# A change to a kernel

A Trainium2 kernel in raw Bass. Each change is traced through the code before it is run; then its result is given, and at the end why.

## The inputs

From the reference program:

~~~python
D_MODEL = 2048
BATCH = 1
SEQ = 256
DEPTH = 1
SGU_WIDTH = D_MODEL // 2
SGU_CHUNK = 128
SGU_GROUPS = 8
SGU_GROUP_DIM = SGU_WIDTH // SGU_GROUPS
HY_WIDTH = D_MODEL // 2
HY_ORDER = 2
HY_SHORT = 3
HY_EMB = 33
HY_BANDS = (HY_EMB - 1) // 2
HY_FILTER_HIDDEN = 64
HY_DIRS = 2
HY_DECAY_TARGET = 1e-2
HY_FAST_DECAY = 0.3
HY_SLOW_DECAY = 1.5
HY_FILTER_INIT_SCALE = 0.05
N_BRANCHES = 2
D_FF = 4 * D_MODEL
IN_WIDTH = 2 * SGU_WIDTH + (HY_ORDER + 1) * HY_WIDTH + N_BRANCHES * D_MODEL
N_MOD = 6
DEEPNORM_ALPHA = (2.0 * DEPTH) ** 0.25
DEEPNORM_BETA = (8.0 * DEPTH) ** -0.25
LN_EPS = 1e-5
DEPTH_2 = 2
PLE_DIM = 256
POOL_EXPAND = 2
E_POOL = POOL_EXPAND * D_MODEL
POOL_WINDOWS = (2, 4, 8, 16)
N_POOL_GROUPS = len(POOL_WINDOWS)
G_POOL = E_POOL // N_POOL_GROUPS
N_HEADS = D_MODEL // 128
Q_RANK = 512
KV_RANK = 512
NOPE_DIM = 128
ROPE_DIM = 64
V_DIM = 128
QK_DIM = NOPE_DIM + ROPE_DIM
E_MLA = N_HEADS * V_DIM
ROPE_THETA = 10000.0
Q_BLOCK = 128
NEG_INF = -1e30
def setup_inputs(seed=0):
    out = dict(first_inputs(seed))
    for name, value in second_inputs(seed + 1).items():
        if name != "x":
            out[name + "_2"] = value
    return out
def setup_inputs(seed=0):
    import zlib
    import numpy as np
    out = dict(_drawn_inputs(seed))
    spreads = {}
    factors = {'b_ada': 4.589,
     'b_in': 8.0,
     'sgu_ln_g': 8.0,
     'sgu_ln_b': 8.0,
     'sgu_b': 8.0,
     'hy_conv_b': 8.0,
     'hy_w1': 5.372,
     'hy_b1': 8.0,
     'hy_w2': 4.528,
     'hy_b2': 8.0,
     'hy_freq': 8.0,
     'hy_w3': 4.513,
     'b_o': 4.278,
     'b_m1': 8.0,
     'b_m2': 3.976,
     'post_norm_2': 2.74,
     'pool_scale_2': 3.306,
     'mla_q_norm_2': 5.577,
     'mla_kv_norm_2': 3.804,
     'ple_norm_2': 23.172}
    for name, (base, spread) in spreads.items():
        noise = np.random.default_rng([zlib.crc32(name.encode()), seed]).standard_normal(out[name].shape)
        drawn = base * np.exp(spread * noise) if base else spread * noise
        out[name] = __import__('jax').numpy.asarray(drawn.astype(out[name].dtype))
    for name, factor in factors.items():
        out[name] = (out[name] * factor).astype(out[name].dtype)
    return out
~~~

## The kernel

This version passes the check below. Parts that the changes do not touch are left out, as marked.

~~~python
from contextlib import ExitStack
import math
import numpy as np
import concourse.bass as bass
from concourse import mybir
from concourse.alu_op_type import AluOpType as ALU
F32 = mybir.dt.float32
F32R = mybir.dt.float32r
I32 = mybir.dt.int32
ACT = mybir.ActivationFunctionType
AX = mybir.AxisListType
ds = bass.ds
P = 128
S = 256
D = 2048
KT = D // P
W1 = D // 2
FF = 4 * D
CH = 512
# ... lines 20 to 26 left out
NOPE, ROPE, VD = 128, 64, 128
# ... lines 28 to 30 left out
HID = 64
# ... lines 32 to 38 left out
def tables():
# ... lines 40 to 43 left out
    dft = np.stack([cos_tf, -sin_tf, (cos_tf / S).T, (-sin_tf / S).T])
# ... lines 45 to 49 left out
    deltas = np.abs(np.linspace(math.log(1e-2) / 1.5, math.log(1e-2) / 0.3, W1))[None, :]
    window = np.exp(-lin * deltas)
# ... lines 52 to 57 left out
    freq = (10000.0 ** (-np.arange(0, ROPE, 2, dtype=np.float32) / ROPE))[None, :]
    return {
        "k_dft": dft.astype(f32), "k_feats": feats.astype(f32), "k_window": window.astype(f32),
        "k_pool": pool.astype(f32), "k_freq": freq.astype(f32), "k_ident": np.eye(P, dtype=f32),
# ... lines 62 to 64 left out
STREAM = [
    ("first", 1, [("aaaaaawwaa", "")] * 4),
# ... lines 67 to 76 left out
class Stage:
    def __init__(self, kinds, first, rounds, chunks):
        self.first, self.rounds, self.chunks = first, rounds, chunks
# ... lines 80 to 93 left out
    def load(self, i, j):
        return self._line(lambda r: self.first + r * self.length + j, i)
    def before(self, kind, i, j):
        return self._line(lambda r: self.kinds[:self.first + r * self.length + j].count(kind), i)
    def slot(self, j):
        return (self.first + j) % SLOTS
    def landed(self, i, j):
        def parts(n):
            return sum(2 if m < FIRST_LOADS and self.kinds[m] == "a" else 1 for m in range(n % SLOTS, n + 1, SLOTS))
        return self._line(lambda r: 16 * parts(self.first + r * self.length + j), i)
    def freed(self, kind, i, j):
        return self._line(lambda r: self.kinds[:max(self.first + r * self.length + j - SLOTS + 1, 0)].count(kind),
                          i, at_least=True)
    def half(self, i, j):
        return self._line(lambda r: 2 * self.kinds[:self.first + r * self.length + j].count("w"), i)
    def half_slot(self, j, half):
        return (2 * self.kinds[:self.first + j].count("w") + half) % SLOTS
def stages():
    out, kinds = {}, "".join("".join(f + r for f, r in chunks) * n for _, n, chunks in STREAM)
    first = 0
    for name, rounds, chunks in STREAM:
        out[name] = Stage(kinds, first, rounds, chunks)
        first += rounds * out[name].length
# ... lines 117 to 129 left out
def block_kernel(nc, a, out):
    ctx = ExitStack()
    ST = stages()
    def sem(name):
        return ctx.enter_context(nc.semaphore(name))
    ctx.enter_context(nc.sbuf_tensor("slab", [P, 207 * KB // 4], F32))
    def at(name, kb, shape, dt=F32):
        return nc.alloc_sbuf_tensor_at(name, [P, *shape], dt, offset=16512 + int(kb * KB))
    raw = [at(f"raw{i}", 8 * i, [UNIT]) for i in range(SLOTS)]
    w_hi = [at(f"w_hi{i}", 32 + 4 * i, [HALF], F32R) for i in range(SLOTS)]
    w_lo = [at(f"w_lo{i}", 48 + 4 * i, [HALF], F32R) for i in range(SLOTS)]
    res = at("res", 64, [2, D])
    x_hi = at("x_hi", 80, [KT, S], F32R)
    xT = at("xT", 80, [KT, S])
    x_lo = at("x_lo", 96, [KT, S], F32R)
    ya_hi = at("ya_hi", 148, [W1 // P, S], F32R)
    ya_lo = at("ya_lo", 156, [W1 // P, S], F32R)
    acc = [at("ada_acc0", 112, [D]), at("ada_acc1", 120, [D])]
    group_acc = [at(f"group_acc{i}", 112 + 4 * i, [2 * CH]) for i in range(2)]
    dft = at("dft", 128, [4, 2, S])
# ... lines 150 to 155 stand in the diff
    hid_arg = at("hid_arg", 166, [S])
    hid_n = at("hid_n", 167, [S])
    sgu_raw = at("sgu_raw", 168, [8, P])
    h_dif = at("h_dif", 172, [2, CH])
    h_sum = at("h_sum", 176, [2, CH])
    spec_out = [at("spec_out0", 180, [4, CH]), at("spec_out1", 64, [4, CH])]
    vu = at("vu", 140, [2, 2, W1])
    sgu_g = at("sgu_g", 156, [W1])
    sgu_b = at("sgu_b", 160, [W1])
    z_fm = [at(f"z_fm{i}", 176 + 4 * i, [4, S]) for i in range(2)]
    hy = [at(f"hy{i}", 64 + 100 * i, [3, 4, S]) for i in range(2)]
    hy_r = [at(f"hy_r{i}", 64 + 100 * i, [3, 4, S], F32R) for i in range(2)]
    hy_tm = at("hy_tm", 76, [2, CH])
    spec = at("spec", 136, [4, CH])
    prod_re = at("prod_re", 144, [2, CH])
    gate_out = [at("gate_out0", 184, [2, CH]), at("gate_out1", 176, [2, CH])]
    gate_in = [at("gate_in0", 136, [2, 2, CH]), at("gate_in1", 180, [2, 2, CH])]
# ... lines 173 to 241 left out
    freq = at("freq", 189, [ROPE // 2])
# ... lines 243 to 255 left out
    COL = dict(pool_scale=0, q_norm=32, kv_norm=36, sgu_b=40, c=48, ln1_g=64, ln1_b=80, b1=96, b2=97, freq=98, skip=100)
    CONV = dict(z=0, w=24, b=96)
    ps = ctx.enter_context(nc.psum_tensor("ps", [P, 8, CH], F32))
    fm_ps = [ps[:, 4 + 2 * g:6 + 2 * g, :].rearrange("p a (b s) -> p (a b) s", s=S) for g in range(2)]
    xT_ps = [ps[:, 2 + 4 * g:4 + 4 * g, :].rearrange("p a (b s) -> p (a b) s", s=S) for g in range(2)]
    spec_dram = nc.dram_tensor("spec_dram", [2, 2, P, 4 * CH], F32).ap()
    gate_dram = nc.dram_tensor("gate_dram", [S, 2 * D], F32).ap()
    raw_full = [sem(f"raw_full{i}") for i in range(SLOTS)]
    hi_split = sem("hi_split")
    lo_split = sem("lo_split")
    first_done = sem("first_done")
    half_used = sem("half_used")
    ada_added = sem("ada_added")
    acc_zeroed = sem("acc_zeroed")
    acc_ready = [sem(f"acc_ready{i}") for i in range(2)]
    ada_summed = sem("ada_summed")
    mod_ready = sem("mod_ready")
    pair_empty = sem("pair_empty")
    fm_full = sem("fm_full")
    fm_empty = sem("fm_empty")
    fm_hi = sem("fm_hi")
# ... lines 277 to 282 stand in the diff
    vectors_out = sem("vectors_out")
    sgu_wT_out = sem("sgu_wT_out")
    setup_tr = sem("setup_tr")
    rows_zeroed = sem("rows_zeroed")
    ones_set = sem("ones_set")
    c_sig = sem("c_sig")
    cond_ready = sem("cond_ready")
    hid_mm = sem("hid_mm")
    hid_red = sem("hid_red")
# ... lines 292 to 298 stand in the diff
    group_summed = sem("group_summed")
    mod_group = sem("mod_group")
    h_scaled = sem("h_scaled")
    h_hi = sem("h_hi")
    h_lo = sem("h_lo")
    spec_mm = sem("spec_mm")
    spec_copied = sem("spec_copied")
    spec_stored = [sem(f"spec_stored{i}") for i in range(2)]
    bias_full = [sem(f"bias_full{i}") for i in range(2)]
    gelu_done = sem("gelu_done")
    sgu_consts = sem("sgu_consts")
    v_step = sem("v_step")
    s_step = sem("s_step")
    g_step = sem("g_step")
    var_ready = sem("var_ready")
    std_ready = sem("std_ready")
# ... lines 315 to 384 left out
    N_VECTORS = 20
    ADA_COLS = [0, 1, 3, 2, 4, 5]
    ADA_ACC = [0, 1, 1, 0, 1, 0]
    ADA_NTH = [0, 0, 1, 1, 2, 2]
    IN_COLS = ([W1, W1 + CH, 0, CH] + [2 * W1 + W1 * part_n + CH * b for b in range(2) for part_n in range(3)] +
               [5 * W1 + CH * n for n in range(8)])
# ... lines 391 to 409 left out
    def cols(c):
        return slice(c * CH, (c + 1) * CH)
# ... lines 412 to 419 left out
    def _(sync):
# ... lines 421 to 440 left out
        def by_chunk(w, q, col, kts=4, width=CH):
            return w.rearrange("(k p) n -> p k n", p=P)[:, kts * q:kts * (q + 1), ds(col, width)]
        w_ada = a["w_ada"][0].rearrange("(k p) n -> p k n", p=P)
        def ada(n, block_n):
            col = ADA_COLS[block_n] * D
            return w_ada[:, ds(n, 1), col:col + D]
        def load_bias(n, col):
# ... lines 448 to 450 left out
            sync.dma_start(bias_bc[slot][:], a["b_in"][0, col:col + CH].partition_broadcast(P)) \
# ... lines 452 to 455 left out
        st = ST["first"]
# ... lines 457 to 527 left out
        def chunks(st, w, col):
            per = KT // 4
            rounds(sync, st, lambda i: [load(st, i, j, by_chunk(w, j % per, i * (2 * CH) + (j // per) * CH + col))
# ... lines 531 to 573 left out
            sync.dma_start(rows_out[:, t, cols(3)], res[:, t, cols(3)]).then_inc(out_stored, 16)
        sync.wait_ge(out_stored, 80)
    @block.gpsimd
    def _(pool):
        steps = [0]
        def then(ins):
            steps[0] += 1
            ins.then_inc(g_step, 1)
            pool.wait_ge(g_step, steps[0])
        nc.gpsimd.memset(rows_b[:], 0.0).then_inc(rows_zeroed, 1)
        nc.gpsimd.memset(ones[:], 1.0).then_inc(ones_set, 1)
        nc.gpsimd.memset(ones_m[:], 1.0).then_inc(ones_set, 1)
        nc.gpsimd.memset(eps[:, 0:1], RMS_EPS).then_inc(ones_set, 1)
        nc.gpsimd.memset(eps[:, 1:2], LN_EPS).then_inc(ones_set, 1)
        def start_acc(b):
            buf = acc[ADA_ACC[b]]
            nc.gpsimd.memset(buf[:], 0.0).then_inc(acc_zeroed, 1)
# ... lines 591 to 598 stand in the diff
            (sgu_raw[:], a["sgu_w"][0].rearrange("g q p -> q g p")),
# ... lines 600 to 606 stand in the diff
        start_acc(3)
        def load_spec(n):
            b, o = n // 2, n % 2
            pool.dma_start(spec[:].rearrange("p a n -> p (a n)"), spec_dram[o, b]).then_inc(spec_in, 16)
        for slot in range(2):
            pool.wait_ge(spec_stored[slot], 32)
        pool.wait_ge(fm_full, 6)
        load_spec(0)
        pool.wait_ge(mod_ready, 1)
        start_acc(4)
        pool.wait_ge(hy_i, 1)
        load_spec(1)
        pool.wait_ge(fm_full, 7)
        load_spec(2)
        pool.wait_ge(hy_i, 2)
        load_spec(3)
        for i in range(4):
# ... lines 624 to 638 left out
        pool.dma_start(bias_o[:], a["b_o"][0].partition_broadcast(P)).then_inc(bias_o_in, 16)
# ... lines 640 to 644 left out
        def load_ln(c):
            for n, name in enumerate(("ln1_g", "ln1_b", "b_m2")):
                pool.dma_start(lnp[c % 2][:, n], a[name][0, cols(c)].partition_broadcast(P)).then_inc(ln_in[c % 2], 16)
# ... lines 648 to 655 left out
        pool.dma_start(ln2_g[:], a["ln2_g"][0].partition_broadcast(P)).then_inc(ln2_in, 16)
        pool.dma_start(ln2_b[:], a["ln2_b"][0].partition_broadcast(P)).then_inc(ln2_in, 16)
# ... lines 658 to 663 left out
        pool.dma_start(post_g[0][:], a["post_norm_2"][0].partition_broadcast(P)).then_inc(post_in[0], 16)
# ... lines 665 to 670 left out
        pool.dma_start(post_g[1][:], a["post_norm_2"][1].partition_broadcast(P)).then_inc(post_in[1], 16)
    @block.tensor
    def _(pe):
        mm = nc.tensor.matmul
        def products(st, i, j, half, kt, hi, lo, banks, first, last, tiles=(0, 1)):
            slot = st.half_slot(j, half)
            pe.wait_ge(lo_split, st.half(i, j) + half + 1)
            for c in range(2):
                wh, wl = (w[slot][:, c * CH:(c + 1) * CH] for w in (w_hi, w_lo))
                k = kt + c if isinstance(kt, int) else kt[0]
                start, stop = (first and c == 0, last and c == 1) if isinstance(kt, int) else (first, last)
                for t in tiles:
# ... lines 683 to 685 left out
                    mm(bank, xh, wl, start=start, stop=False)
                    mm(bank, xh, wh, start=False, stop=False)
                    ins = mm(bank, xl, wh, start=False, stop=stop)
# ... lines 689 to 742 left out
        def chunk_fm(st, i, c, m):
# ... lines 744 to 746 left out
            for kind in "".join(st.chunks[c]):
                if kind == "w":
                    for half in range(2):
                        slot = st.half_slot(j, half)
                        pe.wait_ge(lo_split, st.half(i, j) + half + 1)
                        for e in range(2):
                            k = kt + e
                            for ct in range(4):
                                wh, wl = (w[slot][:, e * CH + ct * P:e * CH + (ct + 1) * P] for w in (w_hi, w_lo))
                                to = ps[:, 2 * (m % 2) + ct // 2, ct % 2 * S:(ct % 2 + 1) * S]
                                mm(to, wl, x_hi[:, k, :], start=k == 0 and ct % 2 == 0, stop=False,
                                   skip_group_check=True)
                                mm(to, wh, x_hi[:, k, :], start=False, stop=False, skip_group_check=True)
                                ins = mm(to, wh, x_lo[:, k, :], start=False, stop=k == KT - 1,
# ... lines 761 to 764 left out
        def turn(g, src, q, slot=None):
# ... lines 766 to 777 left out
                    ins = nc.tensor.transpose(fm_ps[g % 2][:, k, t * P:(t + 1) * P],
                                              q_tm[:, t, 4 * q + k, 0:VD], ident[:])
            ins.then_inc(fm_full, 1)
        def ada_sum(b, bank):
            pe.wait_ge(ada_added, 16 * (b + 1))
            for k in range(KT):
                ins = mm(ps[:, bank, k:k + 1], acc[ADA_ACC[b]][:, k * P:(k + 1) * P], ones[:, 0:1],
                         start=True, stop=True)
            ins.then_inc(ada_summed, 1)
        pe.wait_ge(ident_in, 16)
        pe.wait_ge(c_in, 16)
        nc.tensor.transpose(ps[:, 4, 0:KT], c_rows[0:KT, :], ident[0:KT, 0:KT]).then_inc(c_turned, 1)
        pe.wait_ge(vectors_in, 16 * N_VECTORS)
        nc.tensor.transpose(ps[:, 5, 0:P], rows_a[:], ident[:])
        nc.tensor.transpose(ps[:, 5, P:2 * P], rows_b[:], ident[:])
        nc.tensor.transpose(ps[:, 5, 3 * P:3 * P + 120], rows_c[0:120, :], ident[0:120, 0:120])
# ... lines 794 to 801 stand in the diff
            for k in range(4):
                for t in range(2):
                    ins = nc.tensor.transpose(xT_ps[q % 2][:, k, t * P:(t + 1) * P],
                                              res[:, t, (4 * q + k) * P:(4 * q + k + 1) * P], ident[:])
            ins.then_inc(fm_full, 1)
# ... lines 807 to 842 stand in the diff
            ins.then_inc(group_summed, 1)
# ... lines 844 to 849 stand in the diff
                pe.wait_ge(sgu_wT_out, 1)
# ... lines 851 to 858 stand in the diff
                    products(st, 0, 10 * q + 6 + c, half, 4 * q + 2 * half, x_hi, x_lo, pair(c),
                             q == 0 and half == 0, q == 3 and half == 1)
        st = ST["in_vu"]
        chunk(st, 0, 0, 2, 2, x_hi, x_lo)
        chunk(st, 0, 1, 3, 3, x_hi, x_lo)
        st = ST["in_h"]
        for i in range(2):
            for c in range(2):
                chunk_fm(st, i, c, 4 + 2 * i + c)
        pe.wait_ge(vn_ready, 2)
        for t in range(2):
            for g in range(8):
                ins = mm(ps[:, 4 + 2 * t + g // 4, (g % 4) * P:(g % 4 + 1) * P], sgu_wT[:, g],
                         vu[:, 0, t, g * P:(g + 1) * P], start=True, stop=True)
            ins.then_inc(sgu_mm, 1)
        st = ST["in_h2"]
# ... lines 875 to 894 left out
        def forward(n):
# ... lines 896 to 900 left out
            for m in range(2):
                for f in range(2):
                    for t in range(2):
                        ins = mm(ps[:, 4 + 2 * m + f, :], dft[:, m, t, f * P:(f + 1) * P], hy_tm[:, t, :],
                                 start=t == 0, stop=t == 1)
            ins.then_inc(hy_f, 1)
        def inverse(n):
            pe.wait_ge(hy_prod, n + 1)
            for ct in range(4):
                for m, part in enumerate((prod_re[:], spec[:, 2:4])):
                    for f in range(2):
                        ins = mm(ps[:, 4 + ct // 2, ct % 2 * S:(ct % 2 + 1) * S], part[:, f, ct * P:(ct + 1) * P],
                                 dft[:, 2 + m, f, :], start=m + f == 0, stop=m + f == 2)
# ... lines 914 to 926 left out
        for i in range(4):
            chunk(st, 0, 2 * i, i * 2 + 18, 0, ya_hi, ya_lo, W1 // P)
            if i == 0:
                pe.wait_ge(fm_lo, 8)
            if i == 1:
                pe.wait_ge(ada_added, 16 * 4)
                pe.wait_ge(fm_empty, 8)
                for n in range(4):
                    ins = mm(ps[:, 4 + n, :], ones_m[:], acc[0][:, n * CH:(n + 1) * CH], start=True, stop=True)
                ins.then_inc(ada_summed, 1)
            chunk(st, 0, 2 * i + 1, i * 2 + 19, 1, yb(1), yb(2), W1 // P)
# ... lines 938 to 985 left out
        for n in range(4):
            ins = mm(ps[:, 4 + n, :], ones_m[:], acc[0][:, n * CH:(n + 1) * CH], start=True, stop=True)
# ... lines 988 to 995 left out
        def pool_turn(g, n_group, c):
# ... lines 997 to 999 left out
            for k in range(4):
                f = slice(k * P, (k + 1) * P)
                m = pool_m[:, ds(n_group, 1)].rearrange("p a t s -> p (a t) s")
                mm(fm_ps[slot][:, k, 0:P], u[:, 0, f], m[:, 0, 0:P], start=True, stop=True)
                mm(fm_ps[slot][:, k, P:S], u[:, 0, f], m[:, 0, P:S], start=True, stop=False)
                ins = mm(fm_ps[slot][:, k, P:S], u[:, 1, f], m[:, 1, P:S], start=False, stop=True)
# ... lines 1006 to 1042 left out
        for layer in range(2):
# ... lines 1044 to 1076 left out
        for half in range(2):
            pe.wait_ge(lo_split, st.half(0, 0) + half + 1)
            slot = st.half_slot(0, half)
            for q in range(8):
# ... lines 1081 to 1083 left out
                mm(bank, wl, x_hi[:, k, :], start=k == 0, stop=False)
                mm(bank, wh, x_hi[:, k, :], start=False, stop=False)
                ins = mm(bank, wh, x_lo[:, k, :], start=False, stop=k == KT - 1)
# ... lines 1087 to 1119 left out
        def head_score(h):
# ... lines 1121 to 1125 left out
            for t in range(2):
                keys = slice(0, (t + 1) * P)
                bank = ps[:, 5, t * P:(2 * t + 1) * P]
                mm(bank, qk[:, 0, t * P:(t + 1) * P], qk[:, 1, keys], start=True, stop=False)
                ins = mm(bank, qp[:, t * P:(t + 1) * P], k_peT[:, keys], start=False, stop=True)
# ... lines 1131 to 1138 left out
        def head_value(h):
# ... lines 1140 to 1146 left out
            mm(ps[:, 7, 0:P], pt[:, 0], v[:, 0], start=True, stop=True)
            mm(ps[:, 7, P:2 * P], pt[:, 1], v[:, 0], start=True, stop=False)
            mm(ps[:, 7, P:2 * P], pt[:, 2], v[:, 1], start=False, stop=True).then_inc(o_mm, 1)
# ... lines 1150 to 1181 left out
        def o_operand(rest, first):
            return lambda k: first[:, k] if k < 4 else rest[:, k]
# ... lines 1184 to 1201 left out
    def _(act):
# ... lines 1203 to 1210 left out
        def round_half(st, i, j, half):
# ... lines 1212 to 1217 left out
            nc.scalar.copy(by_ktile(st, w_hi[st.half_slot(j, half)][:, 0:n]), raw_half(st, j, half)).then_inc(hi_split, 1)
# ... lines 1219 to 1228 left out
        def run(st, i, hook, before=None, tail=None):
# ... lines 1230 to 1248 left out
        def group_read(g, s, read):
# ... lines 1250 to 1254 left out
            if read is None:
                ins = nc.scalar.copy(y[:], ps_g)
# ... lines 1257 to 1260 left out
        def group_round(g, s, hi):
            act.wait_ge(fm_empty, g + 1)
            nc.scalar.copy(hi, y_fm[s % 2][:]).then_inc(fm_hi, 1)
        def direct(g, hi, scale=None, slot=None):
            act.wait_ge(fm_full, g + 1)
            bank = fm_ps[g % 2 if slot is None else slot]
            if scale is None:
                ins = nc.scalar.copy(hi, bank)
# ... lines 1269 to 1272 left out
        def direct_affine(g, q, scale, bias):
# ... lines 1274 to 1280 left out
            nc.scalar.copy(x_hi[:, 4 * q + 2:4 * q + 4], y_fm[q % 2][:, 2:4]).then_inc(direct_hi, 1)
# ... lines 1282 to 1290 left out
        soon = [
            (feats[0:EMB, :], a["k_feats"], hidden_in), (w1[0:EMB, :], a["hy_w1"][0], hidden_in),
            (w2[0:HID, :], a["hy_w2"][0], hidden_in), (rows_b[96:97, 0:HID], a["hy_b1"], vectors_in),
            (rows_b[97:98, 0:HID], a["hy_b2"], vectors_in), (rows_b[98:99, 0:HID], a["hy_freq"], vectors_in),
        ]
        vectors = [
            (rows_a[0:64, :], rows("b_m1")), (rows_a[64:96, :], rows("pre_norm_2")),
            (rows_a[96:128, :], rows("ple_norm_2")), (pos_i[0:2, :], rows("positions_2")),
            (rows_b[0:32, :], rows("pool_scale_2")), (rows_b[32:36, :], rows("mla_q_norm_2")),
            (rows_b[36:40, :], rows("mla_kv_norm_2")), (rows_b[40:48, :], a["sgu_b"][0]),
            (rows_b[64:80, :], rows("ln1_g")), (rows_b[80:96, :], rows("ln1_b")),
            (rows_b[100:116, :], a["hy_skip"][0].rearrange("o (k p) -> (o k) p", p=P)),
            (rows_c[0:24, :], rows("b_in")[2 * W1 // P:5 * W1 // P]),
            (rows_c[24:96, :], a["hy_conv_w"][0].rearrange("j (k p) -> (j k) p", p=P)),
            (rows_c[96:120, :], rows("hy_conv_b")),
            (rows_d[0:16, :], rows("ln2_g")), (rows_d[16:32, :], rows("ln2_b")), (rows_d[32:64, :], rows("b_ada")[0:2 * KT]),
        ]
        assert len(vectors) + 3 == N_VECTORS
        act.dma_start(ident[:], a["k_ident"]).then_inc(ident_in, 16)
        act.wait_ge(rows_zeroed, 1)
        for dst, src, done in soon:
            act.dma_start(dst, src).then_inc(done, 16)
        act.wait_ge(ones_set, 1)
# ... lines 1314 to 1339 stand in the diff
                part = slice(2 * half, 2 * half + 2)
                nc.scalar.copy(x_hi[:, 4 * q + 2 * half:4 * q + 2 * half + 2], y_fm[q % 2][:, part]) \
                    .then_inc(fm_hi if half else h_hi, 1)
        st = ST["first"]
# ... lines 1344 to 1351 stand in the diff
                               ps[:, 4:6, :].rearrange("p a n -> p (a n)")).then_inc(sgu_wT_out, 1)
        def gelu(n):
            act.wait_ge(pair_empty, n + 1)
            part = vu[:, n // 2, :, (n % 2) * CH:(n % 2 + 1) * CH]
            nc.scalar.activation(part, part, ACT.Gelu).then_inc(gelu_done, 1)
        run_at(ST["in_vu"], 0, {2: lambda: gelu(0), 6: lambda: gelu(1), 14: lambda: gelu(2)})
        def conv_column(name, n, ct, tap=0):
            col = CONV[name] + 24 * tap + n % 3 * (W1 // P) + n // 3 * 4 + ct
            return fm_c[:, col:col + 1]
        def conv_center(n):
            act.wait_ge(half_used, chunk_end(ST["in_h"], n // 2, n % 2) if n < 4 else chunk_end(ST["in_h2"], 0, n - 4))
            act.wait_ge(pair_empty, 4 + n)
            if n >= 2:
                act.wait_ge(conv_done, n - 1)
            if n == 0:
                act.wait_ge(fm_full, 4)
                for slot in range(2):
                    act.wait_ge(spec_stored[slot], 32)
# ... lines 1370 to 1411 left out
        def signal_copy(n):
            act.wait_ge(tm_full, n + 1)
            nc.scalar.copy(hy_tm[:], ps[:, 6:8, :]).then_inc(tm_ready, 1)
        def yb_round(b):
            act.wait_ge(hy_gated, 2 * b + 2)
            nc.scalar.copy(hy_r[b][:, 1], hy[b][:, 0]).then_inc(fm_hi, 1)
# ... lines 1418 to 1422 left out
        def mix_hook(_, c):
# ... lines 1424 to 1427 left out
            elif c == 3:
                act.wait_ge(ada_summed, 2)
                act.wait_ge(mod_ready, 1)
                nc.scalar.copy(acc[0][:], ps[:, 4:8, :].rearrange("p a n -> p (a n)")).then_inc(mod_ready, 1)
# ... lines 1432 to 1467 left out
        def ff_round(c, u):
            if c == 0:
                act.wait_ge(ff_ready, u + 1)
            nc.scalar.copy(x_hi[:, 4 * (u % 4):4 * (u % 4) + 4], ff[:, 4 * u:4 * u + 4]).then_inc(fm_hi, 1)
# ... lines 1472 to 1479 left out
        def gate2_copy():
            act.wait_ge(ada_summed, 4)
            nc.scalar.copy(acc[0][:], ps[:, 4:8, :].rearrange("p a n -> p (a n)")).then_inc(g2_ready, 1)
# ... lines 1483 to 1548 left out
        def proj_copy(layer, n):
# ... lines 1550 to 1553 left out
            nc.scalar.copy(proj[layer][:, :, cols(n)], ps[:, 2 * (m % 2):2 * (m % 2) + 2, :]).then_inc(pair_empty, 1)
# ... lines 1555 to 1559 left out
        def gate_sigmoid(layer, c, tiles=(0, 1)):
# ... lines 1561 to 1603 left out
        def rope_sines():
            act.wait_ge(angles, 1)
            for table in (rope_cos, rope_sin):
                nc.scalar.activation(table[:], table[:], ACT.Sin).then_inc(sines, 1)
# ... lines 1608 to 1610 left out
        def latent_root(which):
# ... lines 1612 to 1616 left out
            part = slice(2 * which, 2 * which + 2)
# ... lines 1618 to 1636 left out
        def latent_out(st, n, m, to):
            act.wait_ge(half_used, chunk_end(st, 0, n))
            nc.scalar.copy(to[:, :, cols(n)], ps[:, 2 * (m % 2):2 * (m % 2) + 2, :]).then_inc(pair_empty, 1)
# ... lines 1640 to 1647 left out
        def head_turned(h):
# ... lines 1649 to 1651 left out
            nc.scalar.copy(qk_fm[h % 2][:].rearrange("p a s -> p (a s)"), ps[:, 4, :]).then_inc(qk_out, 1)
        def head_exp(h):
# ... lines 1654 to 1656 left out
            for t in range(2):
                blocks = slice(t, 2 * t + 1)
# ... lines 1659 to 1661 left out
        def head_probT(h):
# ... lines 1663 to 1665 left out
            nc.scalar.copy(probT[h % 2][:].rearrange("p b k -> p (b k)"), ps[:, 6, 0:3 * P]) \
# ... lines 1667 to 1711 left out
    def _(dve):
        steps = [0]
        tt, tsc, stt = nc.vector.tensor_tensor, nc.vector.tensor_scalar, nc.vector.scalar_tensor_tensor
# ... lines 1715 to 1718 left out
        def rest_unit(st, i, j):
            for half in range(2):
                rest_half(st, i, j, half)
        def rest_half(st, i, j, half):
# ... lines 1723 to 1725 left out
            tt(by_ktile(st, w_lo[slot][:, 0:n]), raw_half(st, j, half),
               by_ktile(st, w_hi[slot][:, 0:n].bitcast(F32)), ALU.subtract).then_inc(lo_split, 1)
# ... lines 1728 to 1741 left out
        def add_ada(st, i, j, block_n, kk):
# ... lines 1743 to 1749 left out
            stt(out=buf[:], in0=raw[st.slot(j)][:], scalar=cond[:, ds(kk, 1)], in1=buf[:], op0=ALU.mult,
                op1=ALU.add).then_inc(ada_added, 1)
        def run(st, i, hook, ada=None, before=None, tail=None):
# ... lines 1753 to 1755 left out
            for c, (front, rest) in enumerate(st.chunks):
                for n, kind in enumerate(front + rest):
                    if n == len(front):
                        hook(i, c)
                    if kind == "w":
                        rest_unit(st, i, j)
# ... lines 1762 to 1770 left out
        def direct_rest(g, d, hi, lo, scale=None):
            dve.wait_ge(direct_hi, d + 1)
            bank = fm_ps[g % 2]
            if scale is None:
                ins = tt(lo, bank, hi.bitcast(F32), ALU.subtract)
            else:
                for k in range(4):
                    ins = stt(out=lo[:, k], in0=bank[:, k], scalar=scale[:, k:k + 1], in1=hi[:, k].bitcast(F32),
                              op0=ALU.mult, op1=ALU.subtract)
            ins.then_inc(fm_empty, 1)
        def group_rest(s, hi, lo):
            dve.wait_ge(fm_hi, s + 1)
            tt(lo, y_fm[s % 2][:], hi.bitcast(F32), ALU.subtract).then_inc(fm_lo, 1)
# ... lines 1784 to 1786 left out
        def vectors_turned():
            dve.wait_ge(vectors_in, 16 * N_VECTORS)
# ... lines 1789 to 1795 left out
            tsc(fm_e[:, 1], ps[:, 5, 296 + KT:328], 1.0, None, ALU.add)
            nc.vector.tensor_copy(fm_b[:], ps[:, 5, P:2 * P]).then_inc(vectors_out, 1)
            dve.wait_ge(vectors_out, 1)
        def sine_arg(buf, n, k):
            then(tsc(n, buf, INV_2PI, MAGIC, ALU.mult, ALU.add))
            then(tsc(n, n, MAGIC, None, ALU.subtract))
            for c in TWO_PI:
                then(stt(out=buf, in0=n, scalar=-c, in1=buf, op0=ALU.mult, op1=ALU.add))
            return tsc(buf, buf, SIN_MAX, -SIN_MAX, ALU.min, ALU.max)
        def hidden(layer):
            dve.wait_ge(hid_mm, layer + 1)
            bias = fm_b[0:HID, COL["b1"] + layer:COL["b1"] + layer + 1]
            freq = fm_b[0:HID, COL["freq"]:COL["freq"] + 1]
            then(tsc(hid_arg[0:HID, :], ps[0:HID, 0, 0:S], bias, freq, ALU.add, ALU.mult))
            sine_arg(hid_arg[0:HID, :], hid_n[0:HID, :], layer).then_inc(hid_red, 1)
        def filter_part(it, d):
            dve.wait_ge(filt_mm, 2 * it + d + 1)
            if it:
# ... lines 1814 to 1824 stand in the diff
            then(tsc(rope_cos[:], rope_sin[:], math.pi / 2, None, ALU.add))
            sine_arg(rope_cos[:], ang_n[:], 0).then_inc(angles, 1)
        def add_first(q, u):
            st, j = ST["first"], 10 * q + (u if u < 6 else u + 2)
            dve.wait_ge(raw_full[st.slot(j)], st.landed(0, j))
            if u:
                dve.wait_ge(ada_added, 8 * q + u)
            elif q >= 2:
                dve.wait_ge(group_summed, q - 1)
            buf = group_acc[q % 2]
            for e in range(2):
                part = raw[st.slot(j)][:, e * 2 * CH:(e + 1) * 2 * CH]
                gain = cond[:, 2 * u + e:2 * u + e + 1]
                if u + e == 0:
                    ins = tsc(buf[:], part, gain, None, ALU.mult)
                else:
                    ins = stt(out=buf[:], in0=part, scalar=gain, in1=buf[:], op0=ALU.mult, op1=ALU.add)
# ... lines 1842 to 1844 left out
        def group_scale(q):
            dve.wait_ge(group_summed, q + 1)
            part = slice(4 * q, 4 * q + 4)
            tt(mod[:, 0:2, part], ps[:, 4, 0:8].rearrange("p (b k) -> p b k", b=2), fm_e[:, :, part], ALU.add) \
                .then_inc(mod_group, 1)
            dve.wait_ge(mod_group, q + 1)
            dve.wait_ge(fm_empty, q + 1)
            if q >= 2:
                dve.wait_ge(fm_lo, q - 1)
            for k in range(4):
                n = 4 * q + k
                ins = tsc(y_fm[q % 2][:, k], xT[:, n], mod[:, 1, n:n + 1], mod[:, 0, n:n + 1],
                          ALU.mult, ALU.add)
                if k % 2:
                    ins.then_inc(h_scaled, 1)
        def group_lo(q):
            for half in range(2):
                dve.wait_ge(fm_hi if half else h_hi, q + 1)
# ... lines 1863 to 1869 stand in the diff
                if q == 0:
                    EARLY.get(u, lambda: None)()
                elif u == 0:
# ... lines 1873 to 1882 stand in the diff
        group_lo(3)
        def out_of_pair(done, m, out_):
            dve.wait_ge(half_used, done)
            if m == 10:
                dve.wait_ge(pair_empty, 10)
            dve.wait_ge(bias_full[m % 2], 16 * ((m if m < 4 else m - 6) // 2 + 1))
            bias = bias_bc[m % 2][:].unsqueeze(1).to_broadcast([P, 2, CH])
            tt(out_, ps[:, 2 * (m % 2):2 * (m % 2) + 2, :], bias, ALU.add).then_inc(pair_empty, 1)
        def vu_out(m):
            done = ST["first"].half(0, 36 + m) + 2 if m < 2 else chunk_end(ST["in_vu"], 0, m - 2)
            out_of_pair(done, m, vu[:, m // 2, :, (m % 2) * CH:(m % 2 + 1) * CH])
        def conv_sides(n):
            dve.wait_ge(z_fm_ready, n + 1)
            z, to = z_fm[n % 2], hy[n // 3]
            col = n % 3 * (W1 // P) + n // 3 * 4
            for tap in (0, 2):
                for ct in range(4):
                    o, i = to[:, n % 3, ct], z[:, ct]
                    o, i = (o[:, 1:S], i[:, 0:S - 1]) if tap == 0 else (o[:, 0:S - 1], i[:, 1:S])
                    w = CONV["w"] + 24 * tap + col + ct
                    ins = stt(out=o, in0=i, scalar=fm_c[:, w:w + 1], in1=o, op0=ALU.mult, op1=ALU.add)
# ... lines 1904 to 1916 left out
        def sgu_norm():
            dve.wait_ge(gelu_done, 2)
            for t in range(2):
                moments(vu[:, 0], W1, t)
            tsc(rstd[:, 0], mv[:, :, 1], LN_EPS, None, ALU.add).then_inc(var_ready, 1)
        def sgu_norm2():
# ... lines 1923 to 1925 left out
            for t in range(2):
                v = vu[:, 0, t]
                then(tsc(v, v, mv[:, t, 0:1], rstd[:, 1, t:t + 1], ALU.subtract, ALU.mult))
                then(tt(v, v, sgu_g[:], ALU.mult))
                tt(v, v, sgu_b[:], ALU.add).then_inc(vn_ready, 1)
# ... lines 1931 to 1943 left out
        def sgu_gate():
            dve.wait_ge(gelu_done, 4)
            for t in range(2):
                dve.wait_ge(sgu_mm, t + 1)
                for g in range(8):
                    u = vu[:, 1, t, g * P:(g + 1) * P]
                    ins = stt(out=u, in0=ps[:, 4 + 2 * t + g // 4, (g % 4) * P:(g % 4 + 1) * P],
                              scalar=fm_b[:, COL["sgu_b"] + g:COL["sgu_b"] + g + 1], in1=u, op0=ALU.add, op1=ALU.mult)
# ... lines 1952 to 1957 left out
        def multiply(n):
# ... lines 1959 to 1964 left out
            tt(prod_re[:], prod_re[:], hy_tm[:], ALU.subtract)
            then(tt(k_im, re, k_im, ALU.mult))
            then(tt(hy_tm[:], im, k_re, ALU.mult))
            tt(k_im, k_im, hy_tm[:], ALU.add).then_inc(hy_prod, 1)
        def regate(n):
# ... lines 1970 to 1975 left out
            for ct in range(4):
                y, col = hy[b][:, 0, ct], COL["skip"] + 8 * o + 4 * b + ct
                ins = stt(out=y, in0=y, scalar=fm_b[:, col:col + 1], in1=ps[:, 4 + ct // 2, ct % 2 * S:(ct % 2 + 1) * S],
                          op0=ALU.mult, op1=ALU.add)
# ... lines 1980 to 1985 left out
        def yb_rest(b):
            dve.wait_ge(fm_hi, 7 + b)
            tt(hy_r[b][:, 2], hy[b][:, 0], hy_r[b][:, 1].bitcast(F32), ALU.subtract).then_inc(fm_lo, 1)
# ... lines 1989 to 2009 left out
        def mix_out(i, branch):
# ... lines 2011 to 2018 left out
            else:
                tt(mix_b[:], banks, gate_in[n][:, 1], ALU.mult).then_inc(pair_empty, 1)
                dve.wait_ge(pair_empty, 18 + 2 * i + 2)
                tt(mixed[n][:], mixed[n][:], mix_b[:], ALU.add).then_inc(mix_ready, 1)
# ... lines 2023 to 2039 left out
        def branch_add(which, st, c, tiles=(0, 1)):
            part = slice(tiles[0], tiles[-1] + 1)
# ... lines 2042 to 2051 left out
            then(tt(res[:, part, cols(c)], res[:, part, cols(c)], tmp[:, part], ALU.add))
# ... lines 2053 to 2060 left out
        def o_prepare(c):
# ... lines 2062 to 2066 left out
            then(stt(out=res[:, :, cols(c)], in0=res[:, :, cols(c)], scalar=ALPHA, in1=wide(bias_o[:, cols(c)]),
                     op0=ALU.mult, op1=ALU.add))
# ... lines 2069 to 2083 left out
        def normalize(q):
            for t in range(2):
                part = res[:, t, cols(q)]
                ins = tsc(part, part, mv[:, t, 0:1], rstd[:, 1, t:t + 1], ALU.subtract, ALU.mult)
            ins.then_inc(normed_ready, 1)
        def affine_rest(g, q, d, scale, bias):
            dve.wait_ge(fm_full, g + 1)
            y = y_fm[q % 2]
            def scaled(k):
                n = 4 * q + k
                return tsc(y[:, k], fm_ps[g % 2][:, k], scale[:, n:n + 1], bias[:, n:n + 1], ALU.mult, ALU.add)
# ... lines 2095 to 2099 left out
            for k in (0, 2):
                dve.wait_ge(direct_hi, d + 2 * q + 1 + k // 2)
                part = slice(4 * q + k, 4 * q + k + 2)
                ins = tt(x_lo[:, part], y[:, k:k + 2], x_hi[:, part].bitcast(F32), ALU.subtract)
            ins.then_inc(fm_empty, 1)
        def copy_pair(st, i, c, slot, to, free=None):
# ... lines 2106 to 2123 left out
        def first_norm():
# ... lines 2125 to 2127 left out
            tsc(mod[:, 3], ps[:, 6, 0:KT], 1.0, None, ALU.add).then_inc(mod_ready, 1)
# ... lines 2129 to 2131 left out
            then(tt(mod[:, 5], mod[:, 5], mod[:, 2], ALU.add))
# ... lines 2133 to 2150 left out
        def ff_rest(c, u):
            dve.wait_ge(fm_hi, 9 + 16 * c + u)
            s = 4 * (u % 4)
            tt(x_lo[:, s:s + 4], ff[:, 4 * u:4 * u + 4], x_hi[:, s:s + 4].bitcast(F32), ALU.subtract).then_inc(fm_lo, 1)
# ... lines 2155 to 2163 left out
        def ff_prepare(c):
# ... lines 2165 to 2170 left out
            then(stt(out=shift, in0=shift, scalar=ALPHA, in1=bias, op0=ALU.mult, op1=ALU.add))
            then(stt(out=part, in0=part, scalar=ALPHA, in1=wide(gain), op0=ALU.mult, op1=ALU.mult))
            tt(part, part, wide(shift), ALU.add).then_inc(prep_done, 1)
# ... lines 2174 to 2194 left out
        def pool_u_out(n):
# ... lines 2196 to 2198 left out
            for t in range(2):
                ins = tsc(u_stage[n % 2][:, t], pair_bank(n, t), rms[:, RMS_X2, 2, t:t + 1], None, ALU.mult)
# ... lines 2201 to 2214 left out
        def x2_out(c):
            if c == 0:
                dve.wait_ge(ln2_in, 32)
            for n in (c, c + 1):
# ... lines 2219 to 2221 left out
                tt(part, part, wide(ln2_b[:, cols(n)]), ALU.add).then_inc(res_ready, 1)
# ... lines 2223 to 2291 left out
        def add_mixer(layer, c):
            dve.wait_ge(pair_empty, M_MIXER[layer] + c + 1)
            for t in range(2):
                ins = stt(out=res[:, t, cols(c)], in0=mix_out_tm[layer][:, t, cols(c)],
                          scalar=rms[:, RMS_OUT[layer], 2, t:t + 1], in1=res[:, t, cols(c)], op0=ALU.mult, op1=ALU.add)
# ... lines 2297 to 2304 left out
        def gate_add(layer, c, tiles=(0, 1)):
            dve.wait_ge(pair_empty, M_GATE[layer] + c + 1 + (tiles == (1,)))
            part = slice(tiles[0], tiles[-1] + 1)
            gated = gate_sig_tm[c % 2][:, part]
            then(tt(gated, gated, proj[layer][:, part, cols(c)], ALU.mult))
            tt(res[:, part, cols(c)], res[:, part, cols(c)], gated, ALU.add).then_inc(res_ready, 1)
# ... lines 2311 to 2346 left out
        def latent_norm(which):
            dve.wait_ge(lat_sq, 1 + which)
            part = slice(2 * which, 2 * which + 2)
            then(nc.vector.reciprocal(lat_ss[:, 2, part], lat_ss[:, 1, part]))
            for t in range(2):
                ins = tsc(lat[:, t, which], lat[:, t, which], lat_ss[:, 2, 2 * which + t:2 * which + t + 1], None, ALU.mult)
            ins.then_inc(lat_ready, 1)
        def latent_in(which):
            dve.wait_ge(half_used, chunk_end(ST["mla_in"], 0, which))
            for t in range(2):
                ins = tsc(lat[:, t, which], pair_bank(which, t), rms[:, RMS_H2, 2, t:t + 1], None, ALU.mult)
# ... lines 2358 to 2379 left out
        def rotate(x1, x2, cos, sin, scratch, done=None):
# ... lines 2381 to 2383 left out
            tt(x1, scratch(0), scratch(1), ALU.subtract)
            ins = tt(x2, scratch(2), scratch(3), ALU.add)
# ... lines 2386 to 2397 left out
        def w_uq_hook(i, c):
# ... lines 2399 to 2401 left out
            if c == 2:
                direct_rest(62, DIRECT["kv"], kv_hi[:], kv_lo[:], fm_b[:, COL["kv_norm"]:COL["kv_norm"] + 4])
                dve.wait_ge(k_pe_turned, 1)
                for t in range(2):
                    ins = tsc(k_pe[:, t], ps[:, 7, S + t * ROPE:S + (t + 1) * ROPE], rms[:, RMS_H2, 2, t:t + 1], None,
# ... lines 2407 to 2433 left out
        def head_scores(h):
# ... lines 2435 to 2437 left out
            then(stt(out=score[h % 2][:].rearrange("p b k -> p (b k)"), in0=ps[:, 5, 0:3 * P],
                     scalar=SM_SCALE, in1=mask[:].rearrange("p b k -> p (b k)"), op0=ALU.mult, op1=ALU.add))
# ... lines 2440 to 2442 left out
            tsc(sm_max[:, h % 4], sm_max[:, h % 4], -1.0, None, ALU.mult).then_inc(score_ready, 1)
        def head_out(h):
            dve.wait_ge(o_mm, h + 1)
            then(nc.vector.reciprocal(sm_inv[:, h % 4], sm_sum[:, h % 4]))
            for t in range(2):
                ins = tsc(q_tm[:, t, h, 0:VD], ps[:, 7, t * P:(t + 1) * P], sm_inv[:, h % 4, t:t + 1], None, ALU.mult)
# ... lines 2449 to 2503 left out
~~~

## The check

Each version is built for the chip and then run in the instruction-level simulator with its race detector on. The run must end, and the outputs must be finite and agree with the reference within bounds. A version can fail by a data race, a semaphore race, a deadlock, NaN or inf, wrong values, a read of memory that it has not written, or a refusal by the build. The simulator fills memory that was never written with NaN and refuses most reads of bytes that still belong to an earlier tile.

## Change 1, to the kernel above

~~~diff
--- before.py
+++ after.py
@@ -150,6 +150,7 @@
     sgu_wT = at("sgu_wT", 136, [8, P])
     window = at("window", 140, [2, W1])
     w3 = at("w3", 148, [4 * W1])
+    w3_sum = at("w3_sum", 120, [2 * W1])
     feats = at("feats", 164, [S])
     w1 = at("w1", 165, [HID])
     w2 = at("w2", 165.25, [HID])
@@ -277,6 +278,7 @@
     fm_lo = sem("fm_lo")
     vectors_in = sem("vectors_in")
     hidden_in = sem("hidden_in")
+    w3_in = sem("w3_in")
     matrices_in = sem("matrices_in")
     sgu_turned = sem("sgu_turned")
     x_loaded = sem("x_loaded")
@@ -292,7 +294,7 @@
     hid_sin = sem("hid_sin")
     filt_mm = sem("filt_mm")
     filt_win = sem("filt_win")
-    hid_neg = sem("hid_neg")
+    w3_ready = sem("w3_ready")
     c_in = sem("c_in")
     ident_in = sem("ident_in")
     c_turned = sem("c_turned")
@@ -591,8 +593,8 @@
             pool.wait_ge(acc_zeroed, b - 1)
             col = ADA_COLS[b] * D
             pool.dma_start(buf[0:1, :], a["b_ada"][:, col:col + D]).then_inc(acc_ready[ADA_ACC[b]], 16)
+        pool.wait_ge(vectors_in, 16 * N_VECTORS)
         pool.dma_start(res[:], a["x"][0].rearrange("(t p) n -> p t n", p=P)).then_inc(x_loaded, 16)
-        start_acc(2)
         matrices = [
             (window[:], a["k_window"].rearrange("(t p) n -> p t n", p=P)),
             (dft[:], a["k_dft"].rearrange("m (t p) n -> p m t n", p=P)),
@@ -600,7 +602,8 @@
         ]
         for dst, src in matrices:
             pool.dma_start(dst, src).then_inc(matrices_in, 16)
-        pool.wait_ge(spec_mm, 8)
+        pool.wait_ge(filt_mm, 8)
+        start_acc(2)
         pool.dma_start(sgu_g[:], a["sgu_ln_g"][0].partition_broadcast(P)).then_inc(sgu_consts, 16)
         pool.dma_start(sgu_b[:], a["sgu_ln_b"][0].partition_broadcast(P)).then_inc(sgu_consts, 16)
         pool.wait_ge(group_summed, 4)
@@ -794,8 +797,10 @@
         nc.tensor.transpose(ps[:, 5, 264:328], rows_d[0:64, :], ident[0:64, 0:64])
         pe.wait_ge(pos_ready, 1)
         nc.tensor.transpose(ps[:, 5, 2 * P:2 * P + 2], pos_f[0:2, :], ident[0:2, 0:2]).then_inc(setup_tr, 1)
-        pe.wait_ge(hidden_in, 80)
+        pe.wait_ge(hidden_in, 48)
         mm(ps[0:HID, 0, 0:S], w1[0:EMB, :], feats[0:EMB, :], start=True, stop=True).then_inc(hid_mm, 1)
+        pe.wait_ge(hid_sin, 1)
+        mm(ps[0:HID, 0, 0:S], w2[0:HID, :], hid_arg[0:HID, :], start=True, stop=True).then_inc(hid_mm, 1)
         def turn_x(q):
             if q >= 2:
                 pe.wait_ge(fm_empty, q - 1)
@@ -807,36 +812,31 @@
         pe.wait_ge(x_loaded, 16)
         for q in range(4):
             turn_x(q)
-        pe.wait_ge(hid_sin, 1)
-        mm(ps[0:HID, 0, 0:S], w2[0:HID, :], hid_arg[0:HID, :], start=True, stop=True).then_inc(hid_mm, 1)
         pe.wait_ge(hid_sin, 2)
         pe.wait_ge(vectors_out, 1)
         pe.wait_ge(cond_ready, 1)
-        pe.wait_ge(hid_neg, 1)
+        pe.wait_ge(w3_ready, 2)
         pe.wait_ge(fm_empty, 4)
         pe.wait_ge(ones_set, 2)
         pe.wait_ge(matrices_in, 48)
         def filter_product(it, d):
             o, c = it // 2, it % 2
-            if it + d:
-                pe.wait_ge(filt_win, 2 * it + d)
+            if it:
+                pe.wait_ge(spec_copied, 2 * it - 1 + d)
             for t in range(2):
-                fwd, bwd = (w3[0:HID, (2 * e + o) * W1 + c * CH:(2 * e + o) * W1 + (c + 1) * CH] for e in range(2))
-                part = slice(t * P, (t + 1) * P)
-                mm(ps[:, 4 + t, :], hid_arg[0:HID, part], fwd, start=True, stop=False)
-                ins = mm(ps[:, 4 + t, :], (hid_n if d else hid_arg)[0:HID, part], bwd, start=False, stop=True)
+                col = o * W1 + c * CH
+                part = w3[0:HID, 2 * W1 + col:2 * W1 + col + CH] if d else w3_sum[0:HID, col:col + CH]
+                ins = mm(ps[:, 4 + 2 * d + t, :], hid_arg[0:HID, t * P:(t + 1) * P], part, start=True, stop=True)
             ins.then_inc(filt_mm, 1)
         def spectrum(it, m):
             pe.wait_ge(filt_win, 2 * it + m + 1)
-            if it + m:
-                pe.wait_ge(spec_copied, 2 * it + m)
             for f in range(2):
                 for t in range(2):
-                    ins = mm(ps[:, 6 + f, :], dft[:, m, t, f * P:(f + 1) * P], (h_sum, h_dif)[m][:, t, :],
+                    ins = mm(ps[:, 4 + 2 * m + f, :], dft[:, m, t, f * P:(f + 1) * P], (h_sum, h_dif)[m][:, t, :],
                              start=t == 0, stop=t == 1)
             ins.then_inc(spec_mm, 1)
         def group_sum(q):
-            pe.wait_ge(filt_win, 2 * q + 2)
+            pe.wait_ge(spec_copied, 2 * q + 1)
             pe.wait_ge(ada_added, 8 * (q + 1))
             for n in range(8):
                 ins = mm(ps[:, 4, n:n + 1], group_acc[q % 2][:, n * P:(n + 1) * P], ones[:, 0:1], start=True, stop=True)
@@ -844,6 +844,7 @@
         st = ST["first"]
         for q in range(4):
             if q == 1:
+                pe.wait_ge(mod_group, 1)
                 for g in range(8):
                     ins = nc.tensor.transpose(ps[:, 4 + g // 4, (g % 4) * P:(g % 4 + 1) * P], sgu_raw[:, g], ident[:])
                 ins.then_inc(sgu_turned, 1)
@@ -851,8 +852,8 @@
             filter_product(q, 0)
             filter_product(q, 1)
             spectrum(q, 0)
+            group_sum(q)
             spectrum(q, 1)
-            group_sum(q)
             for c in range(2):
                 for half in range(2):
                     pe.wait_ge(fm_lo if half else h_lo, q + 1)
@@ -1314,26 +1315,26 @@
         nc.scalar.activation(warm[:], ones[:], ACT.Sigmoid)
         act.wait_ge(c_turned, 1)
         nc.scalar.activation(sig_c[:], ps[:, 4, 0:KT], ACT.Sigmoid).then_inc(c_sig, 1)
-        act.dma_start(w3[0:HID, :], a["hy_w3"][0]).then_inc(hidden_in, 16)
-        act.dma_start(freq[:], a["k_freq"][0].partition_broadcast(P)).then_inc(hidden_in, 16)
         for dst, src in vectors:
             act.dma_start(dst, src).then_inc(vectors_in, 16)
+        act.dma_start(w3[0:HID, :], a["hy_w3"][0]).then_inc(w3_in, 16)
+        act.dma_start(freq[:], a["k_freq"][0].partition_broadcast(P)).then_inc(w3_in, 16)
+        for layer in range(2):
+            act.wait_ge(hid_red, layer + 1)
+            nc.scalar.activation(hid_arg[0:HID, :], hid_arg[0:HID, :], ACT.Sin).then_inc(hid_sin, 1)
         for q in range(4):
             act.wait_ge(fm_full, q + 1)
             nc.scalar.copy(xT[:, 4 * q:4 * q + 4, :], xT_ps[q % 2]).then_inc(fm_empty, 1)
-        for layer in range(2):
-            act.wait_ge(hid_red, layer + 1)
-            nc.scalar.activation(hid_arg[0:HID, :], hid_arg[0:HID, :], ACT.Sin).then_inc(hid_sin, 1)
-        def spectrum_out(it):
+        def spectrum_out(it, m):
             slot = 1 - it % 2
-            for m in range(2):
-                act.wait_ge(spec_mm, 2 * it + m + 1)
-                if it >= 2 and m == 0:
-                    act.wait_ge(spec_stored[slot], 16)
-                nc.scalar.copy(spec_out[slot][:, 2 * m:2 * m + 2], ps[:, 6:8, :]).then_inc(spec_copied, 1)
-            act.wait_ge(spec_copied, 2 * it + 2)
-            act.dma_start(spec_dram[it // 2, it % 2], spec_out[slot][:].rearrange("p a n -> p (a n)")) \
-                .then_inc(spec_stored[slot], 16)
+            act.wait_ge(spec_mm, 2 * it + m + 1)
+            if it >= 2 and m == 0:
+                act.wait_ge(spec_stored[slot], 16)
+            nc.scalar.copy(spec_out[slot][:, 2 * m:2 * m + 2], ps[:, 4 + 2 * m:6 + 2 * m, :]).then_inc(spec_copied, 1)
+            if m:
+                act.wait_ge(spec_copied, 2 * it + 2)
+                act.dma_start(spec_dram[it // 2, it % 2], spec_out[slot][:].rearrange("p a n -> p (a n)")) \
+                    .then_inc(spec_stored[slot], 16)
         def group_hi(q):
             for half in range(2):
                 act.wait_ge(h_scaled, 2 * q + half + 1)
@@ -1344,8 +1345,9 @@
         for q in range(4):
             for c in range(2):
                 round_unit(st, 0, 10 * q + 6 + c)
-            spectrum_out(q)
+            spectrum_out(q, 0)
             group_hi(q)
+            spectrum_out(q, 1)
             if q == 0:
                 act.wait_ge(sgu_turned, 1)
                 nc.scalar.copy(sgu_wT[:].rearrange("p g q -> p (g q)"),
@@ -1814,11 +1816,13 @@
                 dve.wait_ge(spec_mm, 2 * it + d - 1)
             c = it % 2
             tt((h_sum, h_dif)[d][:], ps[:, 4:6, :], window[:, :, c * CH:(c + 1) * CH], ALU.mult).then_inc(filt_win, 1)
-        def negate_hidden():
-            dve.wait_ge(hid_sin, 2)
-            tsc(hid_n[0:HID, :], hid_arg[0:HID, :], -1.0, None, ALU.mult).then_inc(hid_neg, 1)
+        def filter_weights():
+            dve.wait_ge(w3_in, 32)
+            fwd, bwd = w3[0:HID, 0:2 * W1], w3[0:HID, 2 * W1:4 * W1]
+            tt(w3_sum[0:HID, :], fwd, bwd, ALU.add).then_inc(w3_ready, 1)
+            dve.wait_ge(w3_ready, 1)
+            tt(bwd, fwd, bwd, ALU.subtract).then_inc(w3_ready, 1)
         def rope_angles():
-            dve.wait_ge(hidden_in, 80)
             for t in range(2):
                 then(tsc(rope_sin[:, t], freq[:], pos[:, t:t + 1], None, ALU.mult))
             then(sine_arg(rope_sin[:], ang_n[:], 0))
@@ -1863,7 +1867,7 @@
                 part = slice(4 * q + 2 * half, 4 * q + 2 * half + 2)
                 tt(x_lo[:, part], y_fm[q % 2][:, 2 * half:2 * half + 2], x_hi[:, part].bitcast(F32), ALU.subtract) \
                     .then_inc(fm_lo if half else h_lo, 1)
-        EARLY = {1: vectors_turned, 2: lambda: hidden(0), 3: lambda: hidden(1), 4: negate_hidden}
+        EARLY = {2: vectors_turned, 3: lambda: hidden(0), 4: lambda: hidden(1), 5: filter_weights}
         for q in range(4):
             for u in range(6):
                 add_first(q, u)
@@ -1873,10 +1877,10 @@
                     group_scale(q - 1)
                 elif u == 1:
                     group_lo(q - 1)
-            filter_part(q, 0)
-            for c in range(2):
-                rest_unit(ST["first"], 0, 10 * q + 6 + c)
-            filter_part(q, 1)
+            rest_unit(ST["first"], 0, 10 * q + 6)
+            for d in range(2):
+                filter_part(q, d)
+            rest_unit(ST["first"], 0, 10 * q + 7)
             for u in (6, 7):
                 add_first(q, u)
         group_scale(3)
~~~

### Trace

1. The diff, hunk by hunk.
 - `w3_sum` at 120 KB, 8 KiB, i.e. 120–128.
 - New semaphore `w3_in`; `hid_neg` becomes `w3_ready`.
 - Pool: a `vectors_in` wait before the x load; `start_acc(2)` moves after a `filt_mm` 8 wait that replaces `spec_mm` 8.
 - PE setup: `hidden_in` 80 becomes 48; the second hidden matmul moves before the x transposes.
 - PE: `filter_product` writes banks `4 + 2 * d + t`, `spectrum` writes `4 + 2 * m + f`, and `spec_copied` waits replace others; `group_sum` moves between the two spectra; a `mod_group` wait is added.
 - ACT: w3 and freq load after the vectors; the Sin calls precede the xT copies; `spectrum_out` is split by m and reads `4 + 2 * m:6 + 2 * m`.
 - DVE: `filter_weights` replaces `negate_hidden`; `rope_angles` loses its wait; `EARLY` shifts by one; both `filter_part` calls move between the two `rest_unit` calls.

2. Does `w3_sum` meet live bytes? 120–128 is `acc[1]`. Blocks 2 and 4 use it by `ADA_ACC`; the first stage accumulates in `group_acc` at 112–120. `start_acc(2)` now follows `pool.wait_ge(filt_mm, 8)`, the completion of filter_product(3, 1), and matmuls complete in program order, so every `w3_sum` read is over. The sgu_g and sgu_b loads land on 156–164, inside w3 (148–164), and the same wait covers PE's w3 reads. Occupants of 120–128 in left-out lines are not visible, but this range was `acc[1]` from the start before the change.

3. Loading counts. `soon` has three entries on `hidden_in`, 48, matching PE's wait. w3 and freq give `w3_in` 32, matching DVE. `vectors_in` gets 3 + 17 = 20 increments, 320, matching pool's new wait. Pool's memset for `rows_zeroed` precedes that wait, so ACT is not held by pool there.

4. `filter_weights` arithmetic. The old columns were `(2 * e + o) * W1 + c * CH`: forward in 0–2W1, backward in 2W1–4W1. The sum with hid_arg is the old d = 0; fwd − bwd with hid_arg equals the old d = 1 with the negated hid_n. The second tt overwrites bwd after `dve.wait_ge(w3_ready, 1)`, and PE waits for 2. Values are equivalent.

5. Can the hidden layers deadlock? DVE at q = 0 runs vectors_turned at u = 2, hidden(0) at 3, hidden(1) at 4. PE raises `hid_mm` 1 after setup_tr, then waits `hid_sin` 1. ACT's Sin loop waits `hid_red` 1, from hidden(0). Then `hid_mm` 2, `hid_red` 2, `hid_sin` 2. The xT copies come after on ACT, and PE's turn_x comes after `hid_mm` 2. No cycle. rope_angles' call site is left out; the shown EARLY loop does not call it, and filter_weights waited `w3_in` 32 on the same engine at q = 0.

6. PE bank order. filter_product(0, 0) writes banks 4, 5; filter_product(0, 1) writes 6, 7. Bank 7 earlier held xT for odd q, and `fm_empty` 4 covers ACT's read of it. spectrum(0, 0) waits `filt_win` 1 and writes 4, 5; group_sum(0) waits `spec_copied` 1 and writes bank 4; spectrum(0, 1) waits `filt_win` 2 and writes 6, 7. At it = 1, filter_product(1, 0) waits `spec_copied` 1 and d = 1 waits 2; at it = 3 the waits are 5 and 6. Those match ACT's copies of the right pairs.

7. Is bank 4 free of group_sum's readers? group_scale(q) reads `ps[:, 4, 0:8]`; PE's products of q wait `h_lo` q + 1, raised by group_lo(q) after that read, and only then does iteration q + 1 write bank 4. The sgu transposes at q = 1 also wait `mod_group` 1, and their copy out precedes `sgu_wT_out`. Closed.

8. Which banks does DVE read? The context line in filter_part, unchanged by the diff, is `tt((h_sum, h_dif)[d][:], ps[:, 4:6, :], window[...], ALU.mult).then_inc(filt_win, 1)`. Both d = 0 and d = 1 read banks 4 and 5. For d = 1 the product now lies in banks 6, 7 (4 + 2·1 + t), so the read and its producer no longer agree.

9. Does anything order filter_part(0, 1) against spectrum(0, 0)? DVE: filter_part(0, 0) waits `filt_mm` 1, reads 4, 5 and raises `filt_win` to 1. filter_part(0, 1) waits only `filt_mm` 2; with `if it:` false, there is no spec_mm wait. PE meanwhile finishes filter_product(0, 1), takes `filt_win` 1 and writes banks 4, 5 in spectrum(0, 0). The write does not wait for `filt_win` 2, and the read does not wait for or forbid `spec_mm` 1. A PE write and a DVE read of the same two banks across all partitions are unordered. At it = 1 the wait is `spec_mm` 2·1 + 1 − 1 = 2, which is spectrum(0, 1), so spectrum(1, 0) is again loose; at it = 3 it is 6, one short of the 7 that spectrum(3, 0) raises.

10. What would follow? The Trainium skill's PSUM page states that a TensorE write and a VectorE read on one bank and quadrant at once raise a collision, and that the hardware does not arbitrate. h_dif would also hold the windowed sum filter or spectrum values, never the difference in banks 6, 7, so values would be wrong even on a kind schedule.

11. Remaining order on ACT: spectrum_out(q, 0), group_hi(q), spectrum_out(q, 1). group_hi needs group_scale(q), which needs group_sum(q), which needs `spec_copied` 2q + 1 from the first call. No cycle appears before the race.

12. Forecast: the unordered access between filter_part(q, 1) and spectrum(q, 0) on banks 4 and 5 exists on every schedule from q = 0, well before outputs are compared. Wrong values rank second, behind the race detector's report.

Verdict before the run: it fails with a data race (chance of passing: 3 in 100).

### Result

The version failed with a data race.

~~~text
PsumBankConflict: PSUM bank conflict (core 0): DVE READ(ps) and the earlier PE WRITE(ps) both use PSUM bank 4, partitions 0-31, and nothing orders them: the earlier instruction is PE instruction #46 and engine DVE is only synchronized with PE instructions through #44.
Prior Instruction I-2129 :  PE Matmult out=[dt.float32@ps_set+2048:[[4096, 128], [1, 512]]] in=[dt.float32@h_sum_83_set+512:[[1024, 128], [1, 512]], dt.float32@dft_71_set+256:[[2048, 128], [1, 128]]] start_tensor_calc=False stop_tensor_calc=True tile_size=(128, 128) tile_position=(0, 0) 
Current Instruction I-18272 : DVE TensorTensor wait:S[filt_mm]>=2 out=[dt.float32@h_dif_82_set:[[1024, 128], [1, 1024]]] in=[dt.float32@ps_set+2048:[[4096, 128], [1, 1024]], dt.float32@window_73_set:[[2048, 128], [1024, 2], [1, 512]]] op=AluOpType.mult  update:S[filt_win]++1
~~~

## Trying a fix

Steps 8 and 9 found this fault: DVE's `filt_mm` >= 2 read of `ps_set+2048` is `filter_part(0, 1)`, covered through PE #44; #46 is `spectrum(0, 0)` writing bank 4. The unchanged read `ps[:, 4:6, :]` must follow `d` into the product's pair; extra waits would leave `h_dif` wrong.

~~~diff
--- before.py
+++ after.py
@@ -1816,5 +1816,5 @@
                 dve.wait_ge(spec_mm, 2 * it + d - 1)
             c = it % 2
-            tt((h_sum, h_dif)[d][:], ps[:, 4:6, :], window[:, :, c * CH:(c + 1) * CH], ALU.mult).then_inc(filt_win, 1)
+            tt((h_sum, h_dif)[d][:], ps[:, 4 + 2 * d:6 + 2 * d, :], window[:, :, c * CH:(c + 1) * CH], ALU.mult).then_inc(filt_win, 1)
         def filter_weights():
             dve.wait_ge(w3_in, 32)
~~~

With `d` = 1 the read takes banks 6 and 7, written before `filt_mm` 2 * it + 2 and rewritten by `spectrum(it, 1)` only after `filt_win` 2 * it + 2. Banks 4 and 5 are ordered likewise by `filt_win` 2 * it + 1. No count or space changes. The remaining risk is a second fault hidden behind this one, in the left-out tenants of 120 to 128 KB or the place where `rope_angles` is called; the printed waits show none. Chance of passing: 85 in 100.

The patched version passed the check.

The run confirms that the patched version ends without a race and with outputs within bounds; it was not run on a chip. The patch cures the fault: each filter product is read from the pair of banks it was written to, with no wait added and no part of the change given up. The left-out tenants of 120 to 128 KB and the call site of `rope_angles`, which the forecast named as its remaining risk, raised no report.

## Why change 1 failed

The rule that decides the case: a reader must take its operand from the banks that its producer wrote, and a wait on that producer's semaphore does not order the read against later writes of the producer's engine. `filt_mm` orders the windowing read after the filter product, while `filt_win` 2 * it + 1 lets spectrum(it, 0) into banks 4 and 5.

Before the change both products used banks 4 and 5 and the spectra used 6 and 7, so the same DVE line was right.

A chip would be harmed: `h_dif` never receives the difference filter, and the Trainium skill's PSUM page says accesses by two engines to one bank and quadrant at the same time raise an error.

The trace in hindsight. The forecast was right. Steps 8 and 9 decided it, and they hold: the unchanged `ps[:, 4:6, :]` beside a product in banks 6 and 7, then the missing order against spectrum(0, 0).

Step 2 leaves other occupants of 120–128 to left-out lines, and step 5 leaves the call site of `rope_angles` there too. Wrong values, ranked second, were not reached, since the failing run stopped at the race; the patched version does not have that fault, since d = 1 there reads banks 6 and 7. Its pass settles for the simulator the questions about `w3_sum`, the hidden-layer order and the reuse of bank 4.

To carry over. When a change moves a matmul's output to other PSUM banks, check each engine's read of that result, unchanged context lines included, for the new bank index, and check which later matmul now writes the old banks.
